# A change to a kernel

A Trainium2 kernel in Tile. Each change is traced through the code before it is run; then its result is given, and at the end why.

## The inputs

From the reference program:

~~~python
D_MODEL = 1024
BATCH = 1
SEQ = 1024
DEPTH = 2
DEC_BATCH = 8
DEC_SEQ = 8
PAST_LEN = 256
PAGE_SIZE = 128
N_A_LAYERS = DEPTH // 2
N_B_LAYERS = DEPTH - N_A_LAYERS
SSM_GROUP = 16
N_GROUPS = D_MODEL // SSM_GROUP
SSM_STATE = 64
SSM_CHUNK = 128
DT_MIN = 1e-3
DT_MAX = 1e-1
N_HEADS = 8
HEAD_DIM = 64
V_DIM = 2 * HEAD_DIM
QK_WIDTH = N_HEADS * 2 * HEAD_DIM
V_WIDTH = N_HEADS * V_DIM
D_FF = 2816
CONV_W = 3
Q_BLOCK = 128
NORM_EPS = 1e-6
kernel_name = 'yoco_s5_diffattn_convffn_step'
~~~

The reference program's inputs, by name, type and shape:

~~~text
x_prompt: float32 [1, 1024, 1024]
x_sample: float32 [8, 8, 1024]
state_ssm_re: float32 [1, 8, 64, 64]
state_ssm_im: float32 [1, 8, 64, 64]
state_conv: float32 [2, 8, 2, 5632]
cache_k: float32 [20, 128, 8, 128]
cache_v: float32 [20, 128, 8, 128]
page_table: int32 [8, 2]
a_pre_g: float32 [1, 1024]
a_post_g: float32 [1, 1024]
ssm_lam_re: float32 [1, 64, 64]
ssm_lam_im: float32 [1, 64, 64]
ssm_log_dt: float32 [1, 64]
ssm_b_re: float32 [1, 64, 64, 16]
ssm_b_im: float32 [1, 64, 64, 16]
ssm_c_re: float32 [1, 64, 16, 64]
ssm_c_im: float32 [1, 64, 16, 64]
ssm_d: float32 [1, 1024]
glu_w: float32 [1, 1024, 2048]
kv_norm_g: float32 [1024]
w_k: float32 [1024, 1024]
w_v: float32 [1024, 1024]
b_pre_g: float32 [1, 1024]
b_post_g: float32 [1, 1024]
w_q: float32 [1, 1024, 1024]
lam_q1: float32 [1, 64]
lam_k1: float32 [1, 64]
lam_q2: float32 [1, 64]
lam_k2: float32 [1, 64]
sub_g: float32 [1, 128]
w_o: float32 [1, 1024, 1024]
f_pre_g: float32 [2, 1024]
f_post_g: float32 [2, 1024]
w_up: float32 [2, 1024, 5632]
conv_w: float32 [2, 3, 5632]
conv_b: float32 [2, 5632]
w_down: float32 [2, 2816, 1024]
~~~

## The kernel

This version passes the check below. Parts that the changes do not touch are left out, as marked.

~~~python
import math
from contextlib import ExitStack
import concourse.bass as bass
import concourse.tile as tile
from concourse import mybir
from concourse.bass import ds, ts
from concourse.masks import make_identity
from concourse._compat import with_exitstack
F32 = mybir.dt.float32
BF16 = mybir.dt.bfloat16
F32R = mybir.dt.float32r
I32 = mybir.dt.int32
AF = mybir.ActivationFunctionType
ALU = mybir.AluOpType
AX = mybir.AxisListType
PSUM = bass.MemoryType.PSUM
DRAM = bass.MemoryType.DRAM
P = 128
D = 1024
KT = D // P
SEQ = 1024
NB = 8
NQ = 8
TS = NB * NQ
T = SEQ + TS
NTT = SEQ // P
G = 64
C = 16
S = 64
L = 8
NCH = SEQ // L
NU = NCH + NB
FF = 2816
F2 = 2 * FF
NF = FF // P
NH = 8
HD = 64
VD = 128
PAST = 256
EPS = 1e-6
LAM_INIT = 0.8 - 0.6 * math.exp(-0.3 * 1)
MAGIC = 12582912.0
RSQ_MAGIC = float(0x5F3759DF - (1 << 22) - (1 << 30))
TWO_PI = 6.283185
HALF_PI = 1.5707963
NSPL = ((0, 384), (384, 384), (768, 320))
def bc(ap, axis, n):
    a = ap.unsqueeze(axis)
    shp = list(a.shape)
    shp[axis] = n
    return a.broadcast_to(shp)
def consts():
    import numpy as np
    r = np.arange(P)
    h, j, q = r // 16, (r // 8) % 2, r % 8
    rows = np.stack([8.0 * 2.0 ** -(h + 1.0), q, j == 0, j == 1], axis=1).astype(np.float32)
    sel = ((h * NQ + q)[:, None] == np.arange(NH * NQ)[None, :]).astype(np.float32)
    return {"c_rows": rows, "c_sel": sel}
@with_exitstack
def trunk_kernel(ctx, tc, I, O):
    nc = tc.nc
    V = nc.vector
    A = nc.scalar
    PE = nc.tensor
    GP = nc.gpsimd
    uid = [0]
    def nm(s):
        uid[0] += 1
        return f"{s}_{uid[0]}"
    cpool = ctx.enter_context(tc.tile_pool(name="cpool", bufs=1))
    pspool = ctx.enter_context(tc.tile_pool(name="pspool", bufs=1, space=PSUM))
    dpool = ctx.enter_context(tc.tile_pool(name="dpool", bufs=1, space=DRAM))
    xpool = ctx.enter_context(tc.tile_pool(name="xpool", bufs=1, side="right"))
    def psum(tag="mm"):
        return pspool.tile([P, 512], F32, tag=tag, name=nm(tag), bufs=5 if tag == "mm" else 3)
    def psum_t():
        return psum("tr")
    def ctile(shape, tag, dtype=F32):
        return cpool.tile(shape, dtype, tag=tag, name=tag)
# ... lines 80 to 88 left out
    x1d = dpool.tile([T, D], F32, tag="x1d", name="x1d")
    def flat(t, n=512):
        return t[:, 0:n]
    def rstd_from(pool, ss, n, parts, tag, n_mean=D, bufs=None):
        kw = {"bufs": bufs} if bufs else {}
        v = pool.tile([P, n], F32, tag=tag + "v", name=nm("rv"), **kw)
        s = pool.tile([P, n], F32, tag=tag + "s", name=nm("rs"), **kw)
        r = pool.tile([P, n], F32, tag=tag + "r", name=nm("rr"), **kw)
        p = slice(0, parts)
        V.tensor_scalar(v[p], ss, -0.5 / n_mean, -0.5 * EPS, op0=ALU.mult, op1=ALU.add)
        V.tensor_scalar(r[p].bitcast(I32), v[p].bitcast(I32), -0.5, RSQ_MAGIC, op0=ALU.mult, op1=ALU.add)
        for _ in range(3):
            if n == 1:
                V.scalar_tensor_tensor(s[p], r[p], r[p], v[p], op0=ALU.mult, op1=ALU.mult)
            else:
                V.tensor_tensor(s[p], r[p], r[p], ALU.mult)
                V.tensor_tensor(s[p], s[p], v[p], ALU.mult)
            V.scalar_tensor_tensor(r[p], s[p], 1.5, r[p], op0=ALU.add, op1=ALU.mult)
        return r
    xh = xpool.tile([P, KT, T], F32R, tag="xT_hi", name="xT_hi")
    xl = xpool.tile([P, KT, T], F32R, tag="xT_lo", name="xT_lo")
    def split_evac(hi_ap, lo_ap, ps_ap, scale=None):
        if scale is None:
            A.copy(hi_ap, ps_ap)
            V.tensor_tensor(lo_ap, ps_ap, hi_ap.bitcast(F32), ALU.subtract)
        else:
            A.mul(hi_ap, ps_ap, scale)
            V.scalar_tensor_tensor(lo_ap, ps_ap, scale, hi_ap.bitcast(F32), op0=ALU.mult, op1=ALU.subtract)
    def pexp(pool, out, x, shape, tag):
        def pt(shp, t, dtype=F32):
            return pool.tile(shp, dtype, tag=t, name=nm(t))
# ... lines 120 to 125 left out
        V.tensor_scalar(n, xc, 1.4426950408889634, MAGIC, op0=ALU.mult, op1=ALU.add)
        V.tensor_scalar(n, n, MAGIC, None, op0=ALU.subtract)
# ... lines 128 to 132 left out
        V.tensor_scalar(p2, n, 127.0, 8388608.0, op0=ALU.add, op1=ALU.mult)
        V.scalar_tensor_tensor(out, q, 1.0, p2.bitcast(F32), op0=ALU.add, op1=ALU.mult)
    def s5():
        with ExitStack() as c5:
            small = c5.enter_context(tc.tile_pool(name="s5small", bufs=1, side="right"))
            keep = c5.enter_context(tc.tile_pool(name="s5keep", bufs=1))
            def kt_(shape, tag):
                return (keep if tag in ("Dt", "Yt") else small).tile(shape, F32, tag=tag, name=tag)
            xp = I["x_prompt"][0].rearrange("(k j) d -> k j d", j=L)
            xq = I["x_sample"]
            xsd = dpool.tile([TS, D], F32, tag="xsd", name="xsd")
            def smp(w):
                gw = P // NB * C
                return xsd[:, w * gw : (w + 1) * gw].rearrange("(b j) (g c) -> g b j c", j=L, c=C)
# ... lines 147 to 160 left out
            with tc.tile_pool(name="s5prep", bufs=1, reuse_waits="tile") as pr:
                def pt(shape, tag, dtype=F32):
                    return pr.tile(shape, dtype, tag=tag, name=tag)
# ... lines 164 to 235 left out
                R = pt([G, 10, S], "R")
# ... lines 237 to 266 left out
                NT = pt([G, 4, L, 2, S], "NT")
# ... lines 268 to 286 left out
                EX = pt([G, 4, 2, S], "EX")
# ... lines 288 to 293 left out
                for j in range(L):
                    xj = pr.tile([P, D], F32, tag="xj", name=nm("xj"), bufs=4)
# ... lines 296 to 342 left out
            bp = c5.enter_context(tc.tile_pool(name="s5blk", bufs=2, reuse_waits="tile"))
            up = c5.enter_context(tc.tile_pool(name="s5unit", bufs=2, reuse_waits="tile"))
            BG = 8
            NBK = G // BG
# ... lines 347 to 349 left out
            zs2 = bp.tile([2 * 32, L, P], F32, tag="zs", name="zs2", bufs=1)
            def bt_(tag, bufs=None):
                return bp.tile([P, BG, P], F32, tag=tag, name=nm(tag), **({"bufs": bufs} if bufs else {}))
            def angles(b):
                gs = slice(b * BG, (b + 1) * BG)
                cosT, sinT = bt_("cosT", 3), bt_("sinT", 3)
                GP.tensor_tensor(sinT, bc(Ex[:, 3, gs], 2, NCH), bc(kk, 1, BG), ALU.mult)
                V.tensor_scalar(cosT, sinT, MAGIC, None, op0=ALU.add)
                A.activation(cosT, cosT, AF.Identity, bias=mmagic)
                GP.tensor_tensor(sinT, cosT, sinT, ALU.subtract)
                A.activation(cosT, sinT, AF.Abs)
                A.activation(sinT, sinT, AF.Sin, scale=sgn2pi)
                A.activation(cosT, cosT, AF.Sin, bias=halfpi, scale=-TWO_PI)
                trig[b] = (cosT, sinT)
            def block_in(b):
                chs = slice(b * P, (b + 1) * P)
                xg = bt_("xg")
                zk = bp.tile([P, L, P], F32, tag="zk", name=nm("zk"), bufs=3)
                zs = zs2[32 * (b % 2) : 32 * (b % 2) + NB]
                nc.sync.dma_start(zk, xp[:, :, chs])
                for j in range(L):
                    A.mul(v4(xg)[:, :, j], zk[:, j].rearrange("p (g c) -> p g c", c=C), rs[:, j : j + 1])
                return xg, zk, zs
            def tables(b):
                gs = slice(b * BG, (b + 1) * BG)
                def tb(w):
                    return Dt[:, w, :, gs].rearrange("p j g -> p g j").unsqueeze(3).broadcast_to([P, BG, L, C])
                def yb(w):
                    return Yt[:, w, :, gs].rearrange("p c g -> p g c").unsqueeze(2).broadcast_to([P, BG, L, C])
                gn, cl, cw = bt_("gn"), bt_("cl"), bt_("cw")
# ... lines 380 to 399 left out
            def ut(tag, w=P, bufs=2):
                return up.tile([P, 3, w], F32, tag=tag, name=nm(tag), bufs=bufs)
            units = [(b, u0, min(3, BG - u0)) for b in range(NBK) for u0 in range(0, BG, 3)]
            live = {}
            def stage_t(k):
# ... lines 405 to 407 left out
                U = ut("U", NU, 3)
# ... lines 409 to 428 left out
            def stage_s(k):
# ... lines 430 to 445 left out
                E = ut("E")
# ... lines 447 to 499 left out
            def block(b):
                blocks[b] = block_in(b)
                yield
                yield from tables(b)
# ... lines 504 to 508 left out
            LA = 2
            AT = 0
            BST = (2, 2, 2, 2, 2, 2)
# ... lines 512 to 534 left out
            fs = up.tile([G, 2, S], F32, tag="fs", name="fs", bufs=1)
            ft = up.tile([G, 2, S], F32, tag="ft", name="ft", bufs=1)
# ... lines 537 to 552 left out
            gs_ = up.tile([P, 2, 4, S], F32, tag="gs_", name="gs_", bufs=1)
            gt_ = up.tile([P, 2, 4, S], F32, tag="gt_", name="gt_", bufs=1)
            lre = bc(l4[:, 0], 1, 4)
            lim = bc(l4[:, 1], 1, 4)
            V.tensor_tensor(gs_[:, 0], pv[:, :, 0], lre, ALU.mult)
            V.tensor_tensor(gt_[:, 0], pv[:, :, 1], lim, ALU.mult)
# ... lines 559 to 564 left out
    wstack = ExitStack()
    pools = {}
    ORDER = [NTT] + list(range(NTT))
    ORDER_U = [0, 3, 1, 4, 2, 5, 6, NTT, 7]
    def open_dense():
        pools["w"] = wstack.enter_context(tc.tile_pool(name="wpool", bufs=1, reuse_waits="tile"))
        pools["ph"] = wstack.enter_context(tc.tile_pool(name="phase", bufs=1, reuse_waits="tile"))
    def close_dense():
        wstack.close()
        pools.clear()
    NWX = 11
    def wslot(name, dtype=F32):
        c = pools["wc"] = (pools.get("wc", -1) + 1) % NWX
        return pools["w"].tile([P, 1024], dtype, tag=f"wx{c}", name=nm(name), bufs=1)
    def load_w(parts, gains=None):
        wp = pools["w"]
        raw = wp.tile([P, 1024], F32, tag="raw", name=nm("raw"), bufs=2)
        hi, lo = wslot("whi", F32R), wslot("wlo", F32R)
        for view, src in parts:
# ... lines 584 to 591 left out
    NACC, NGR = 14, 5
    def slot(tag, shape=None, dtype=F32):
        al = {"gx": "acc", "post": "acc", "junk": "gr"}
        shp, bufs = {"acc": ([P, 2 + SEQ + NB * 10], NACC), "gx": ([P, 4, 2 * P], NACC), "gr": ([P, 512], NGR),
                     "xr": ([P, D], 2), "junk": ([P, D], NGR), "post": ([P, D], NACC),
                     "cvo": ([P, 4, 18], 2), "cpar": ([P, 2 * NF, 20], 1), "ss": ([P, 1], 4)}[tag]
        tag = al.get(tag, tag)
        return pools["ph"].tile(shape or shp, dtype, tag=tag, name=nm(tag), bufs=bufs)
    def mm3(out, lh, ll, rh, rl, start, stop, skip=False):
        kw = {"skip_group_check": True} if skip else {}
        PE.matmul(out, lh, rh, start=start, stop=False, **kw)
        PE.matmul(out, lh, rl, start=False, stop=False, **kw)
        PE.matmul(out, ll, rh, start=False, stop=stop, **kw)
    def tokens(tt):
        return (tt * P, P) if tt < NTT else (SEQ, TS)
    def row_bcast(src):
        t = slot("post")
        nc.sync.dma_start(t, src.partition_broadcast(P))
        return t
    def col_gain(src, tag):
        t = pools["ph"].tile([P, KT], F32, tag=tag, name=tag, bufs=1)
        nc.sync.dma_start(t, src.rearrange("(kt p) -> p kt", p=P))
        return t
    def square_sum(y, n):
        junk = slot("junk", dtype=BF16)
        ss = slot("ss")
        A.activation(junk[0:n], y, AF.Square, accum_out=ss[0:n])
        return ss[0:n]
    def rms_rstd(t, n):
        return rstd_from(pools["ph"], square_sum(t, n), 1, n, "n1", bufs=4)
    def tail_a(y, tt, post, xsrc, xdst, last=False):
        t0, n = tokens(tt)
        xr = slot("xr")
        nc.sync.dma_start(xr[0:n], xsrc(tt))
        halves = (slice(512, D), slice(0, 512)) if last else (slice(0, D),)
        ss = square_sum(y, n)
        for hs in halves:
            (V if last else GP).tensor_tensor(y[:, hs], y[:, hs], post[0:n, hs], ALU.mult)
        r = rstd_from(pools["ph"], ss, 1, n, "n1", bufs=4)
        for hs in halves:
            V.scalar_tensor_tensor(y[:, hs], y[:, hs], r[0:n], xr[0:n, hs], op0=ALU.mult, op1=ALU.add)
            nc.sync.dma_start(xdst(tt)[:, hs], y[:, hs])
    def tail_n(y, tt):
        n = tokens(tt)[1]
        r = rms_rstd(y, n)
        A.mul(y, y, r[0:n])
    def transposed(y, n):
        ps = psum_t()
        for c in range(4):
            PE.transpose(ps[:, c * n : (c + 1) * n], y[:, c * P : (c + 1) * P], ident[0:n, 0:n])
        return ps[:, 0 : 4 * n].rearrange("p (c t) -> p c t", c=4)
    def tail_b(y, tt, scale=None):
        t0, n = tokens(tt)
        for h in range(2):
            split_evac(xh[:, 4 * h : 4 * h + 4, t0 : t0 + n], xl[:, 4 * h : 4 * h + 4, t0 : t0 + n],
                       transposed(y[:, 512 * h : 512 * h + 512], n), scale)
    HT = 384
    class Combos:
        def __init__(self):
            self.tiles = [slot("acc", [P, 3, HT], F32R) for _ in range(8)]
        def view(self, s, part, kt, n=1):
            t, a = divmod(4 * s + kt, 3)
            return self.tiles[4 * part + t][:, a : a + n]
        def rhs(self, s, kt):
            return [self.view(s, part, kt)[:, 0] for part in range(2)]
        def store(self, s, t, c0):
            k = 0
            while k < 4:
                n = min(3 - (4 * s + k) % 3, 4 - k)
                hi, lo = [self.view(s, part, k, n)[:, :, c0 : c0 + P] for part in range(2)]
                split_evac(hi, lo, t[:, k : k + n])
                k += n
        def pair(self, ya, yb, tt):
            t0 = tt * P
            tr = lambda y: transposed(y, P)
            t1, t2, t3, t4 = [slot("gr") for _ in range(4)]
            a, b = slice(0, 512), slice(512, D)
            V.tensor_tensor(t1, yb[:, a], ya[:, a], ALU.subtract)
            GP.tensor_tensor(t3, yb[:, b], yb[:, a], ALU.subtract)
            GP.tensor_tensor(t2, yb[:, b], t1, ALU.subtract)
            V.tensor_tensor(t4, ya[:, b], t2, ALU.subtract)
            split_evac(xh[:, 0:4, t0 : t0 + P], xl[:, 0:4, t0 : t0 + P], tr(t1))
            split_evac(xh[:, 4:8, t0 : t0 + P], xl[:, 4:8, t0 : t0 + P], tr(yb[:, b]))
            for s, t in enumerate((t2, t3, t4)):
                self.store(s, tr(t), t0 - HT)
    class Tail:
        def __init__(self):
            self.n, self.q, self.combos = [], [], None
        def add(self, y, tt, *a):
            tail_a(y, tt, *a)
            self.norm()
            self.n.append((y, tt))
            if len(self.q) > 2:
                self.pop()
        def norm(self):
            for a in self.n:
                tail_n(*a)
            self.q += self.n
            self.n = []
        def pop(self):
            if self.q:
                y, tt = self.q.pop(0)
                if self.combos and HT <= tt * P < 2 * HT:
                    self.combos.pair(self.first, y, tt)
                else:
                    tail_b(y, tt)
                    self.first = y
    tail = Tail()
    def x_in(tt):
        t0, n = tokens(tt)
        return I["x_prompt"][0, t0 : t0 + n] if tt < NTT else I["x_sample"].rearrange("b q d -> (b q) d")
    def x_out(tt):
        t0, n = tokens(tt)
        return O["y_prompt"][0, t0 : t0 + n] if tt < NTT else O["y_sample"].rearrange("b q d -> (b q) d")
    def x_scr(buf):
        def f(tt):
            t0, n = tokens(tt)
            return buf[t0 : t0 + n]
        return f
    def sample_pair(t=None):
        t = slot("gx", [P, KT, 2 * TS], F32R) if t is None else t
        A.copy(t[:, :, 0:TS], xh[:, :, SEQ:T].bitcast(F32))
        V.tensor_copy(t[:, :, TS : 2 * TS], xl[:, :, SEQ:T].bitcast(F32))
        return t
    def tok_mm(tt, units, xsx):
        t0, n = tokens(tt)
        ps = psum()
        for kt in range(KT):
            wh, wl = (u[:, kt % 2] for u in units[kt // 2])
            if n == P:
                mm3(ps, xh[:, kt, t0 : t0 + n], xl[:, kt, t0 : t0 + n], wh, wl, kt == 0, kt == KT - 1)
            else:
                PE.matmul(ps, xsx[:, kt], wh, start=kt == 0, stop=False)
                PE.matmul(ps, xsx[:, kt], wl, start=False, stop=kt == KT - 1)
        return ps
    def half_units(wsrc, half, gains=lambda k2: None):
        wv = wsrc.rearrange("(kt p) f -> p kt f", p=P)
        u3 = lambda t: t.rearrange("p (k f) -> p k f", f=512)
        hs = slice(half * 512, half * 512 + 512)
        units = []
        for k2 in range(KT // 2):
            hi, lo = load_w([(u3, wv[:, 2 * k2 : 2 * k2 + 2, hs])], gains(k2))
            units.append((u3(hi), u3(lo)))
        return units
    def fold_sample(dst, ps, t=None):
        t = slot("gr") if t is None else t
        A.copy(t[0:TS], ps[TS : 2 * TS])
        V.tensor_tensor(dst, ps[0:TS], t[0:TS], ALU.add)
    def glu():
        wv = I["glu_w"][0].rearrange("(kt p) f -> p kt f", p=P)
        u4 = lambda t: t.rearrange("p (k s f) -> p k s f", k=2, s=2)
        u3 = lambda t: t.rearrange("p (k f) -> p k f", k=2)
        def units(q):
            us = []
            for k2 in range(KT // 2):
                hi, lo = load_w([(lambda r, s=s: u4(r)[:, :, s],
                                  wv[:, 2 * k2 : 2 * k2 + 2, s * D + q * 256 : s * D + (q + 1) * 256])
                                 for s in range(2)])
                us.append((u3(hi), u3(lo)))
            return us
        ws = units(0)
        xsx = sample_pair()
        post = row_bcast(I["a_post_g"][0])
        ao = {}
        for q in range(4):
            if q:
                ws = units(q)
            qs_ = slice(q * 256, (q + 1) * 256)
            for tt in ORDER_U:
                n = tokens(tt)[1]
                if q == 0:
                    ao[tt] = slot("acc")
                ps = tok_mm(tt, ws, xsx)
                if n < P:
                    g = slot("gr")[0:n]
                    fold_sample(g, ps)
                else:
                    g = ps
                sg = slot("gr")
                A.activation(sg[0:n, 0:256], g[:, 256:512], AF.Sigmoid)
                V.tensor_tensor(ao[tt][0:n, qs_], g[:, 0:256], sg[0:n, 0:256], ALU.mult)
                if q == 3:
                    if tt == 0:
                        tail.combos = Combos()
                    y = ao[tt][0:n, 0:D]
                    tail.add(y, tt, post, x_in, x_scr(x1d))
            if q == 0:
                conv_params(0)
        tail.norm()
    NPAR = 20
    NCV = 18
    LORD = (NTT, 0, 2, 4, 6)
    def conv_params(i):
        cpar = slot("cpar")
        pools["cpar"] = cpar
        for q in range(6):
            fq = min(8, 2 * NF - 8 * q)
            fs = slice(q * 8 * P, (q * 8 + fq) * P)
            rows = slot("xr")
            nc.sync.dma_start(rows[0:3, 0 : fq * P], I["conv_w"][i, :, fs])
            nc.sync.dma_start(rows[3:4, 0 : fq * P], I["conv_b"][i : i + 1, fs])
            nc.sync.dma_start(rows[4:NPAR, 0 : fq * P],
                                I["state_conv"][i].rearrange("b r f -> (b r) f")[:, fs])
            ps = psum_t()
            for f in range(fq):
                PE.transpose(ps[:, f * NPAR : (f + 1) * NPAR], rows[0:NPAR, f * P : (f + 1) * P],
                             ident[0:NPAR, 0:NPAR])
            V.tensor_copy(cpar[:, q * 8 : q * 8 + fq], ps[:, 0 : fq * NPAR].rearrange("p (f r) -> p f r", r=NPAR))
    def ffn_up(i, fpg, down):
        cp = pools["cpar"]
        wv = I["w_up"][i].rearrange("(kt p) f -> p kt f", p=P)
        u3 = lambda t: t.rearrange("p (k f) -> p k f", f=P)
        st, cvos = {}, {}
        cb = tail.combos
        def inputs(f):
            raws, hbs = [], []
            for s in range(2):
                raw = pools["w"].tile([P, 1024], F32, tag="raw", name=nm("raw"), bufs=2)
                rv = u3(raw)
                nc.sync.dma_start(rv, wv[:, :, s * FF + f * P : s * FF + (f + 1) * P])
                GP.tensor_tensor(rv, rv, bc(fpg, 2, P), ALU.mult)
                raws.append(rv)
            a11, a12, a21, a22 = [r[:, 4 * k : 4 * k + 4] for r in raws for k in range(2)]
            s12, s34 = u3(slot("xr")), u3(slot("xr"))
            s1, s2, s3, s4 = [t[:, 4 * k : 4 * k + 4] for t in (s12, s34) for k in range(2)]
            GP.tensor_tensor(s1, a21, a22, ALU.add)
            GP.tensor_tensor(s2, s1, a11, ALU.subtract)
            GP.tensor_tensor(s3, a11, a21, ALU.subtract)
            GP.tensor_tensor(s4, a12, s2, ALU.subtract)
            ws = []
            for r in (raws[0], s12, s34, raws[1]):
                hi, lo = u3(wslot("whi", F32R)), u3(wslot("wlo", F32R))
                split_evac(hi, lo, r)
                ws.append((hi, lo))
            for s in range(2):
                hb = slot("acc")
                hs = hb[:, 2 + SEQ :].rearrange("p (b r) -> p b r", r=10)
                GP.memset(hb[:, 0:2], 0.0)
                GP.tensor_copy(hs[:, :, 0:2], cp[:, s * NF + f, 4:NPAR].rearrange("p (b r) -> p b r", r=2))
                hbs.append(hb)
            st[f] = ws, hbs, []
        def prod(ps, w, k0, rhs, start):
            for k in range(4):
                rh, rl = rhs(k)
                mm3(ps[:, 0:HT], w[0][:, k0 + k], w[1][:, k0 + k], rh, rl, start and k == 0, k == 3, True)
        def x(k0, t0):
            return lambda k: (xh[:, k0 + k, t0 : t0 + HT], xl[:, k0 + k, t0 : t0 + HT])
        NAHEAD = 1
# ... lines 840 to 866 left out
        def rest(f, s):
            ws, hbs, _ = st[f]
            hi, lo = ws[3 * s]
            hb = hbs[s]
            n0, wd = 2 * HT, T - 2 * HT
            hs = hb[:, 2 + SEQ :].rearrange("p (b r) -> p b r", r=10)
            ps = psum()
            for kt in range(KT):
                mm3(ps[:, 0:wd], hi[:, kt], lo[:, kt], xh[:, kt, n0:T], xl[:, kt, n0:T], kt == 0, kt == KT - 1)
            wp = SEQ - n0
            A.copy(hb[:, 2 + n0 : 2 + SEQ], ps[:, 0:wp])
            A.copy(hs[:, :, 2:10], ps[:, wp:wd].rearrange("p (b q) -> p b q", q=NQ))
        def conv(f, s):
            _, hbs, hcs = st[f]
            if s == 0 and f % 2 == 0:
                cvos[f] = slot("cvo")
            cvo = cvos[f - f % 2]
            ft = s * NF + f
            hb = hbs[s]
            hs = hb[:, 2 + SEQ :].rearrange("p (b r) -> p b r", r=10)
            hc = slot("acc")[:, 0:T]
            hcv = hc[:, SEQ:T].rearrange("p (b q) -> p b q", q=NQ)
            A.activation(hc[:, 0:SEQ], hb[:, 2 : 2 + SEQ], AF.Identity, bias=cp[:, ft, 3:4],
                         scale=cp[:, ft, 2:3])
            A.activation(hcv, hs[:, :, 2:10], AF.Identity, bias=cp[:, ft, 3:4], scale=cp[:, ft, 2:3])
            for tap in (1, 0):
                wt = cp[:, ft, tap : tap + 1]
                V.scalar_tensor_tensor(hc[:, 0:SEQ], hb[:, tap : tap + SEQ], wt, hc[:, 0:SEQ],
                                       op0=ALU.mult, op1=ALU.add)
                V.scalar_tensor_tensor(hcv, hs[:, :, tap : tap + NQ], wt, hcv, op0=ALU.mult, op1=ALU.add)
            co = cvo[:, 2 * s + f % 2]
            GP.tensor_copy(co[:, 0:2], hb[:, SEQ : SEQ + 2])
            GP.tensor_copy(co[:, 2:NCV].rearrange("p (b r) -> p b r", r=2), hs[:, :, 8:10])
            if s == 0:
                A.activation(hc, hc, AF.Gelu_apprx_tanh)
            hcs.append(hc)
        def outputs(f):
            hcs = st.pop(f)[2]
            V.tensor_tensor(hcs[1], hcs[0], hcs[1], ALU.mult)
            nc.sync.dma_start(gd[f], hcs[1])
            if f % 2 == 1:
                cvo = cvos.pop(f - 1)
                ps = psum_t()
                for j in range(4):
                    PE.transpose(ps[0:NCV, j * P : (j + 1) * P], cvo[:, j], ident)
                cr = slot("gr")
                A.copy(cr[0:NCV], ps[0:NCV])
                crv = cr.rearrange("r (s f) -> r s f", s=2)
                fs = slice((f - 1) * P, (f + 1) * P)
                nc.sync.dma_start(O["conv_prompt"][i, 0].rearrange("r (s f) -> r s f", s=2)[:, :, fs], crv[0:2])
                nc.sync.dma_start(O["conv_sample"][i].rearrange("b r (s f) -> (b r) s f", s=2)[:, :, fs],
                                    crv[2:NCV])
# ... lines 919 to 937 left out
        tail.combos = None
    class Down:
        WOP = ("b11", "t1", "t2", "b21", "b22", "t3", "t4")
        AOP = {"b11": 0, "b21": 1, "t4": 2, "t1": 3, "t2": 4, "t3": 5, "b22": 6}
        def __init__(self, i):
            self.wv = I["w_down"][i].rearrange("(f p) d -> p f d", p=P)
            last = i == 0
            self.plan = [("p", 0, 2)] + [("s", f, 4) for f in (2, 6, 10, 14)] + [("p" if last else "s", 18, 4)]
            self.steps = []
            for c, (kind, f0, nf) in enumerate(self.plan):
                self.steps += [(c, tt) for tt in (ORDER if kind == "p" else LORD if c == len(self.plan) - 1 else (0, 2, 4, NTT, 6))]
            self.gx, self.ws, self.loads = {}, {}, {}
            fh, fl = [t.rearrange("p k t -> p (k t)") for t in (xh, xl)]
            self.xq = [fh[:, 1024 * j : 1024 * j + 1024] for j in range(7)]
            self.xp = [fl[:, 1024 * j : 1024 * j + 1024] for j in range(3)]
            cut = lambda t, o, n: t[:, o : o + n]
            self.pc = [cut(fl, 3072 + 896 * j, 896) for j in range(6)] + [cut(fh, 7168, 896)]
            self.first = self.pc[1], self.pc[2], self.pc[0]
            self.np, self.staged = 2, 0
        def weights(self, c):
# ... lines 958 to 965 left out
            for e in range(2):
                raw = [pools["w"].tile([P, 1024], F32, tag="raw", name=nm("raw"), bufs=2) for _ in range(2)]
# ... lines 968 to 987 left out
        def load(self, c, n=99):
            if c < len(self.plan):
                if c not in self.loads:
                    self.loads[c] = self.weights(c)
                for _ in range(n):
                    if next(self.loads[c], 0) == 0:
                        break
        def piece(self):
            self.np = (self.np + 1) % 10
            return self.pc[self.np] if self.np < 7 else slot("acc", dtype=F32R)[:, 0:896]
        def upto(self, k):
            while self.staged <= min(k, len(self.steps) - 1):
                self.stage(self.staged)
                self.staged += 1
        def stage(self, k):
            c, tt = self.steps[k]
            kind, f0, nf = self.plan[c]
            t0, n = tokens(tt)
            if kind == "p" or tt == NTT:
                if k == 1:
                    gr = self.gr0[:, P : 3 * P].rearrange("p (f t) -> p f t", f=2)
                else:
                    self.gr0 = gr = slot("xr" if k in (2, 3) else "gr")
                    gr = gr[:, 0 : nf * n].rearrange("p (f t) -> p f t", f=nf)
                if c:
                    gx = slot("gx", dtype=F32R)
                elif k < 2:
                    gx = slot("gr", [P, 2, 2 * P], F32R)
                else:
                    gx = self.first[(k + 1) % 3][:, 0 : 4 * P].rearrange("p (f t) -> p f t", f=2)
                nc.sync.dma_start(gr, gd[f0 : f0 + nf, :, t0 : t0 + n].rearrange("f p t -> p f t"))
                split_evac(gx[:, 0:nf, 0:n], gx[:, 0:nf, n : 2 * n], gr)
                self.gx[k] = gx
                return
            self.gx[k] = []
            for e in range(2):
                gr = slot("gr", [P, 2, 2 * P])
                nc.sync.dma_start(gr, gd[f0 + 2 * e : f0 + 2 * e + 2, :, t0 : t0 + 2 * P].rearrange("f p t -> p f t"))
                hi, lo = [self.piece().rearrange("p (o t) -> p o t", t=P) for _ in range(2)]
                sr = slot("gr").rearrange("p (o t) -> p o t", t=P)
                a11, a21, a12, a22 = [gr[:, f, P * h : P * h + P] for f in range(2) for h in range(2)]
                s1, s2, s3, s4 = [sr[:, o] for o in range(4)]
                GP.tensor_tensor(s1, a21, a22, ALU.add)
                GP.tensor_tensor(s2, s1, a11, ALU.subtract)
                GP.tensor_tensor(s3, a11, a21, ALU.subtract)
                GP.tensor_tensor(s4, a12, s2, ALU.subtract)
                split_evac(hi[:, 0:2], lo[:, 0:2], gr[:, :, 0:P])
# ... lines 1035 to 1037 left out
        def begin(self):
            self.load(0)
            self.upto(1)
    def ffn_down(dn, i, xsrc, xdst, norm):
        acc = {}
        post = [None]
        nch = len(dn.plan)
        def done(tt):
            n = tokens(tt)[1]
            y = acc[tt][0:n, 0:D]
            if n < P:
                u = slot("xr")
                A.copy(u[0:n], acc[tt][n : 2 * n, 0:D])
                V.tensor_tensor(y, y, u[0:n], ALU.add)
            if norm:
                tail.add(y, tt, post[0], xsrc, xdst)
            else:
                tail_a(y, tt, post[0], xsrc, xdst, tt == NTT - 1)
# ... lines 1056 to 1079 left out
        def add(tt, h, ps):
            a = acc[tt][:, h * 512 : (h + 1) * 512]
            V.tensor_tensor(a, ps, a, ALU.add)
        def sample(k, c):
            gx, ws = dn.gx.pop(k), dn.ws[c]
            def prod(ps, o, w, start):
                for e in range(2):
                    for j in range(2):
                        PE.matmul(ps, gx[:, 2 * e + o, 0 : 2 * TS], ws[e, w][j], start=start and e + j == 0,
                                  stop=e + j == 2, skip_group_check=True)
# ... lines 1090 to 1099 left out
            def prod(ps, w, start):
                for e in range(2):
                    (ah, al), (wh, wl) = gx[e], ws[e, w]
                    o = dn.AOP[w]
                    mm3(ps, ah[:, o], al[:, o], wh, wl, start and e == 0, e == 1, True)
# ... lines 1105 to 1129 left out
        def flush():
            while rest:
                g, cn = rest.pop()
                next(g)
                dn.load(cn, 1)
        def finish():
            while ends:
                done(ends.pop(0))
        for k, (c, tt) in enumerate(dn.steps):
# ... lines 1139 to 1174 left out
    def lam_column(lp):
        for t, src in ((kvgc, I["kv_norm_g"]), (bpgc, I["b_pre_g"][0])):
            g = slot("gr")
            nc.sync.dma_start(g[:, 0:KT], src.rearrange("(kt p) -> p kt", p=P))
            A.copy(t, g[:, 0:KT])
        pr_ = lp.tile([P, 2], F32, tag="lpr", name="lpr")
        for k in range(2):
            t = slot("gr")
            a, b = t[:, 0:HD], t[:, HD : 2 * HD]
            nc.sync.dma_start(a, I[f"lam_q{k + 1}"][0].partition_broadcast(P))
            nc.sync.dma_start(b, I[f"lam_k{k + 1}"][0].partition_broadcast(P))
            V.tensor_tensor(a, a, b, ALU.mult)
            V.tensor_reduce(pr_[:, k : k + 1], a, AX.X, ALU.add)
        e = lp.tile([P, 2], F32, tag="le", name="le")
        pexp(lp, e, pr_, [P, 2], "lx")
        V.tensor_tensor(nlam, e[:, 1:2], e[:, 0:1], ALU.subtract)
        V.tensor_scalar(nlam, nlam, -LAM_INIT, None, op0=ALU.add)
        g = slot("gr")
        nc.sync.dma_start(g[:, 0:1], I["sub_g"][0].rearrange("(e o) -> e o", o=1))
        V.tensor_scalar(sgc, g[:, 0:1], 1.0 - LAM_INIT, None, op0=ALU.mult)
    NK = PAST + NQ
    class Samples:
        def __init__(self, pool):
            self.pool = pool
            t = self.t = lambda shape, tag, bufs=1: pool.tile(shape, F32, tag=tag, name=nm(tag), bufs=bufs)
            cst = t([P, 4], "cst")
            GP.dma_start(cst, I["c_rows"])
            cut = lambda w, *ns: [w[:, sum(ns[:i]) : sum(ns[: i + 1])] for i in range(len(ns))]
            bs, s0, s1, self.sel, self.sq, c0 = cut(slot("acc"), NK, NK, NK, NH * NQ, VD, TS)
            c1, *obs = cut(slot("acc"), TS, *[2 * VD] * 4)
            self.sts, self.cbs = (s0, s1), (c0, c1)
            self.obs = [o.rearrange("p (g e) -> p g e", e=VD) for o in obs]
            GP.dma_start(self.sel, I["c_sel"])
            mk = s1
            GP.iota(bs, pattern=[[1, NK]], base=-PAST, channel_multiplier=0, allow_small_or_imprecise_dtypes=True)
            V.tensor_scalar(bs, bs, cst[:, 1:2], None, op0=ALU.subtract)
            V.tensor_scalar(mk, bs, 0.0, -1e32, op0=ALU.is_gt, op1=ALU.mult)
            V.scalar_tensor_tensor(bs, bs, cst[:, 0:1], mk, op0=ALU.mult, op1=ALU.add)
            rc = t([P, 1], "rc")
            V.scalar_tensor_tensor(rc, cst[:, 3:4], nlam, cst[:, 2:3], op0=ALU.mult, op1=ALU.add)
            self.bs, self.rc = bs, rc
            self.pgt = pool.tile([1, NB * 2], I32, tag="pgt", name="pgt", bufs=1)
            GP.dma_start(self.pgt, I["page_table"].rearrange("b n -> (b n)").rearrange("(o x) -> o x", o=1))
            self.kT, self.st, self.w = {}, {}, {}
# ... lines 1219 to 1233 left out
        def new_keys(self):
            ks = slot("acc")[0:TS, 0:D]
            nc.sync.dma_start(ks, kd[SEQ:T])
            self.ksT = slot("cpar", [P, NH, TS])
            ps = psum_t()
            for h in range(NH):
                PE.transpose(ps[:, h * TS : (h + 1) * TS], ks[:, h * P : (h + 1) * P], ident[0:TS, 0:TS])
            V.tensor_copy(self.ksT, ps.rearrange("p (h t) -> p h t", t=TS))
        def page(self, cache, b, n):
            t = slot("acc")
            pg = nc.sync.value_load(self.pgt[0:1, 2 * b + n : 2 * b + n + 1], min_val=0,
                                    max_val=I["cache_k"].shape[0] - 1)
            nc.sync.dma_start(t[:, 0:D], I[cache][ds(pg, 1)].rearrange("o p h e -> (o p) (h e)"))
            return t
# ... lines 1248 to 1278 left out
        def weights(self, b):
            st, cb = self.st.pop(b)
            ps = psum_t()
            for n in range(3):
                w = min(P, NK - n * P)
                PE.matmul(ps[0:w, n * TS : (n + 1) * TS], st[:, n * P : n * P + w], cb, start=True, stop=True)
            if b % 4 == 0:
                self.wt = slot("xr", [P, 4, 3, TS])
            wt = self.wt[:, b % 4]
            A.copy(wt[:, 0:2], ps[:, 0 : 2 * TS].rearrange("p (n t) -> p n t", t=TS))
            A.copy(wt[0:NQ, 2], ps[0:NQ, 2 * TS : 3 * TS])
            self.w[b] = wt
# ... lines 1291 to 1314 left out
    def kv_proj(sa):
# ... lines 1316 to 1325 left out
        def q_steps():
            for half in range(2):
                ps = psum()
                for k2 in range(KT // 2):
                    raw = pools["w"].tile([P, 1024], F32, tag="raw", name=nm("raw"), bufs=2)
# ... lines 1331 to 1378 left out
    def attention():
        with ExitStack() as ca:
            ap1 = ca.enter_context(tc.tile_pool(name="att1", bufs=1, reuse_waits="tile"))
            ap = ca.enter_context(tc.tile_pool(name="att", bufs=1, reuse_waits="tile"))
            def at(shape, tag, bufs=1, dtype=F32, pool=None):
                return (pool or ap).tile(shape, dtype, tag=tag, name=nm(tag), bufs=bufs)
            wq = I["w_q"][0].rearrange("(kt p) f -> p kt f", p=P)
            heads = {}
            QY = (1, 3, 5)
            def bias(h):
                tb = at([P, SEQ], "tb", 2, pool=ap1)
                if h == 0:
                    GP.iota(tb, pattern=[[4, SEQ]], base=-4 * (SEQ - P), channel_multiplier=-4,
                            allow_small_or_imprecise_dtypes=True)
                    GP.affine_select(tb[:, SEQ - P :], tb[:, SEQ - P :], pattern=[[-1, P]], compare_op=ALU.is_ge,
                                     fill=-1e32, base=0, channel_multiplier=1)
                else:
                    GP.tensor_scalar(tb, heads[h - 1]["tb"], 0.5, None, op0=ALU.mult)
                return tb
            def values_in(h):
                v = heads[h]["v"] = at([P, NTT, VD], f"v{h % 2}")
                (nc.sync if h else GP).dma_start(v, vd[0:SEQ, h * P : (h + 1) * P].rearrange("(n p) e -> p n e", p=P))
            def prep(h):
                hc = slice(h * P, (h + 1) * P)
                H = heads[h] = {}
# ... lines 1404 to 1447 left out
            def row_in(tt):
                t0, n = tokens(tt)
                e = D if tt == NTT else D - 2 * P
                rows[tt] = at([P, D], ("kr", "row")[tt % 2])
                nc.sync.dma_start(rows[tt][0:n, 0:e], od[t0 : t0 + n, 0:e])
            def row_T(tt):
                t = rows.pop(tt)
                if tt < NTT:
                    for h in (NH - 2, NH - 1):
                        A.copy(t[:, h * P : (h + 1) * P], heads[h]["oh"][:, tt])
                tail_b(t[0 : tokens(tt)[1]], tt, sgc)
            us = []
            def o_weights(k2):
                wv = I["w_o"][0].rearrange("(kt p) f -> p kt f", p=P)
                tags = (("qwh", "qwl"), ("kh00", "kh10"), ("kl00", "kl10"), ("qx00", "qx10"))[k2]
                raw = at([P, 2, 512], "qraw")
                hi, lo = [at([P, 2, 512], t, 1, F32R) for t in tags]
                nc.sync.dma_start(raw, wv[:, 2 * k2 : 2 * k2 + 2, 0:512])
                A.copy(hi, raw)
                (GP if k2 < OWG else V).tensor_tensor(lo, raw, hi.bitcast(F32), ALU.subtract)
                us.append((hi, lo))
            def o_half(tt, us, xsx):
                t0, n = tokens(tt)
                ps = tok_mm(tt, us, xsx)
                o = at([P, 512], "oo", 2)
                if n == P:
                    A.copy(o, ps)
                else:
                    fold_sample(o[0:n], ps, at([P, 512], "oo", 2))
                (GP if tt in OL else nc.scalar).dma_start(yod[t0 : t0 + n], o[0:n])
            def stage_a(h, i):
                H = heads[h]
# ... lines 1480 to 1482 left out
                S_ = [at([P, SEQ], f"S{j}", 4) for j in range(2)]
# ... lines 1484 to 1499 left out
            def stage_b(h, i, S_, sl, mid=None):
                H = heads[h]
# ... lines 1502 to 1535 left out
            LA = 3
            OL = (0,)
            OWG = 4
            OWN = (-3, -2, -1, 0)
            STEPS = [0, 1, 1, 2, 2, 3, 3, 4, 4, 4]
            steps = {}
            QORD = [0, 1, 2, 3, 4, 5, 6, 7]
            items = [(h, QORD[i] if h < NH - 1 else NTT - 1 - i) for h in range(NH) for i in range(NTT)]
            live = {}
            for n in range(-LA, len(items)):
# ... lines 1546 to 1572 left out
                else:
                    def mid():
                        if i == NTT - 2:
                            o_half(NTT, us, sample_pair(at([P, KT, 2 * TS], "v0", 1, F32R)))
                        else:
                            o_half(i + 2, us, None)
# ... lines 1579 to 1585 left out
    def o_proj():
        ws = half_units(I["w_o"][0], 1)
        post = row_bcast(I["b_post_g"][0])
        conv_params(1)
        xsx = sample_pair()
        for tt in ORDER_U:
            if tt == 0:
                tail.combos = Combos()
            t0, n = tokens(tt)
            y = slot("acc")
            nc.sync.dma_start(y[0:n, 0:512], yod[t0 : t0 + n])
            ps = tok_mm(tt, ws, xsx)
            if n == P:
                A.copy(y[:, 512:D], ps)
            else:
                fold_sample(y[0:n, 512:D], ps)
            tail.add(y[0:n, 0:D], tt, post, x_scr(x2d), x_scr(x3d))
        tail.norm()
    dtile = lambda name, shape: dpool.tile(shape, F32, tag=name, name=name)
    x2d = dtile("x2d", [T, D])
    gd = dtile("gd", [NF, P, T])
    x3d = dtile("x3d", [T, D])
    kd = dtile("kd", [T, D])
    vd = dtile("vd", [T, D])
    od = dtile("od", [T, D])
    yod = dtile("yod", [T, 512])
    kvgc = ctile([P, KT], "kvg")
    bpgc = ctile([P, KT], "bpg")
    nlam = ctile([P, 1], "nlam")
    sgc = ctile([P, 1], "sgc")
    s5()
    open_dense()
    lam_column(cpool)
    glu()
    down = Down(0)
    ffn_up(0, col_gain(I["f_pre_g"][0], "fg"), down)
    ffn_down(down, 0, x_scr(x1d), x_scr(x2d), True)
    with tc.tile_pool(name="satt", bufs=1, reuse_waits="tile") as sp:
        kv_proj(Samples(sp))
    close_dense()
    attention()
    open_dense()
    o_proj()
    down = Down(1)
    ffn_up(1, col_gain(I["f_pre_g"][1], "fg"), down)
    ffn_down(down, 1, x_scr(x3d), x_out, False)
    close_dense()
_INS = ["x_prompt", "x_sample", "state_ssm_re", "state_ssm_im", "state_conv", "cache_k", "cache_v", "page_table",
        "a_pre_g", "a_post_g", "ssm_lam_re", "ssm_lam_im", "ssm_log_dt", "ssm_b_re", "ssm_b_im", "ssm_c_re",
        "ssm_c_im", "ssm_d", "glu_w", "kv_norm_g", "w_k", "w_v", "b_pre_g", "b_post_g", "w_q", "lam_q1", "lam_k1",
        "lam_q2", "lam_k2", "sub_g", "w_o", "f_pre_g", "f_post_g", "w_up", "conv_w", "conv_b", "w_down"]
_OUTS = [("y_prompt", (1, SEQ, D)), ("y_sample", (NB, NQ, D)), ("ssm_re_prompt", (1, 1, G, S)),
         ("ssm_im_prompt", (1, 1, G, S)), ("conv_prompt", (2, 1, 2, F2)), ("k_prompt", (1, SEQ, NH, VD)),
         ("v_prompt", (1, SEQ, NH, VD)), ("ssm_re_sample", (1, NB, G, S)), ("ssm_im_sample", (1, NB, G, S)),
         ("conv_sample", (2, NB, 2, F2)), ("k_sample", (NB, NQ, NH, VD)), ("v_sample", (NB, NQ, NH, VD))]
def kernel(**inputs):
    import numpy as np
# ... lines 1643 to 1645 left out
    arrays, I, O = {}, {}, {}
    for name, a in [(n, inputs[n]) for n in _INS] + list(consts().items()):
        a = np.ascontiguousarray(a)
        arrays[f"in_{name}_dram"] = a
        I[name] = nc.dram_tensor(f"in_{name}_dram", a.shape, mybir.dt.from_np(a.dtype), kind="ExternalInput").ap()
    for name, shape in _OUTS:
        O[name] = nc.dram_tensor(f"out_{name}_dram", shape, F32, kind="ExternalOutput").ap()
# ... lines 1653 to 1657 left out
~~~

## The check

Each version is built for the chip and then run in the instruction-level simulator with its race detector on. The run must end, and the outputs must be finite and agree with the reference within bounds. A version can fail by a data race, a semaphore race, a deadlock, NaN or inf, wrong values, a read of memory that it has not written, or a refusal by the build. The simulator fills memory that was never written with NaN and refuses most reads of bytes that still belong to an earlier tile. Tile gives a tile its slot at its first write; tiles of one tag take their slots in the order in which the code first writes them, while other ready work may be reordered; a deadlock over slots is found when the kernel is built.

## Change 1, to the kernel above

~~~diff
--- before.py
+++ after.py
@@ -43,7 +43,7 @@
 RSQ_MAGIC = float(0x5F3759DF - (1 << 22) - (1 << 30))
 TWO_PI = 6.283185
 HALF_PI = 1.5707963
-NSPL = ((0, 384), (384, 384), (768, 320))
+TG = SEQ + 10 * NB
 def bc(ap, axis, n):
     a = ap.unsqueeze(axis)
     shp = list(a.shape)
@@ -566,6 +566,7 @@
     pools = {}
     ORDER = [NTT] + list(range(NTT))
     ORDER_U = [0, 3, 1, 4, 2, 5, 6, NTT, 7]
+    ORDER_O = [NTT, 0, 3, 1, 4, 2, 5, 6, 7]
     def open_dense():
         pools["w"] = wstack.enter_context(tc.tile_pool(name="wpool", bufs=1, reuse_waits="tile"))
         pools["ph"] = wstack.enter_context(tc.tile_pool(name="phase", bufs=1, reuse_waits="tile"))
@@ -608,10 +609,6 @@
         t = slot("post")
         nc.sync.dma_start(t, src.partition_broadcast(P))
         return t
-    def col_gain(src, tag):
-        t = pools["ph"].tile([P, KT], F32, tag=tag, name=tag, bufs=1)
-        nc.sync.dma_start(t, src.rearrange("(kt p) -> p kt", p=P))
-        return t
     def square_sum(y, n):
         junk = slot("junk", dtype=BF16)
         ss = slot("ss")
@@ -626,15 +623,18 @@
         halves = (slice(512, D), slice(0, 512)) if last else (slice(0, D),)
         ss = square_sum(y, n)
         for hs in halves:
-            (V if last else GP).tensor_tensor(y[:, hs], y[:, hs], post[0:n, hs], ALU.mult)
+            V.tensor_tensor(y[:, hs], y[:, hs], post[0:n, hs], ALU.mult)
         r = rstd_from(pools["ph"], ss, 1, n, "n1", bufs=4)
         for hs in halves:
             V.scalar_tensor_tensor(y[:, hs], y[:, hs], r[0:n], xr[0:n, hs], op0=ALU.mult, op1=ALU.add)
             nc.sync.dma_start(xdst(tt)[:, hs], y[:, hs])
-    def tail_n(y, tt):
+    def tail_n(y, tt, gain=None):
         n = tokens(tt)[1]
         r = rms_rstd(y, n)
-        A.mul(y, y, r[0:n])
+        if gain is None:
+            A.mul(y, y, r[0:n])
+        else:
+            V.scalar_tensor_tensor(y, y, r[0:n], gain[0:n], op0=ALU.mult, op1=ALU.mult)
     def transposed(y, n):
         ps = psum_t()
         for c in range(4):
@@ -667,8 +667,8 @@
             t1, t2, t3, t4 = [slot("gr") for _ in range(4)]
             a, b = slice(0, 512), slice(512, D)
             V.tensor_tensor(t1, yb[:, a], ya[:, a], ALU.subtract)
-            GP.tensor_tensor(t3, yb[:, b], yb[:, a], ALU.subtract)
-            GP.tensor_tensor(t2, yb[:, b], t1, ALU.subtract)
+            V.tensor_tensor(t3, yb[:, b], yb[:, a], ALU.subtract)
+            V.tensor_tensor(t2, yb[:, b], t1, ALU.subtract)
             V.tensor_tensor(t4, ya[:, b], t2, ALU.subtract)
             split_evac(xh[:, 0:4, t0 : t0 + P], xl[:, 0:4, t0 : t0 + P], tr(t1))
             split_evac(xh[:, 4:8, t0 : t0 + P], xl[:, 4:8, t0 : t0 + P], tr(yb[:, b]))
@@ -676,7 +676,7 @@
                 self.store(s, tr(t), t0 - HT)
     class Tail:
         def __init__(self):
-            self.n, self.q, self.combos = [], [], None
+            self.n, self.q, self.combos, self.gain = [], [], None, None
         def add(self, y, tt, *a):
             tail_a(y, tt, *a)
             self.norm()
@@ -685,7 +685,7 @@
                 self.pop()
         def norm(self):
             for a in self.n:
-                tail_n(*a)
+                tail_n(*a, self.gain)
             self.q += self.n
             self.n = []
         def pop(self):
@@ -752,6 +752,7 @@
         ws = units(0)
         xsx = sample_pair()
         post = row_bcast(I["a_post_g"][0])
+        tail.gain = row_bcast(I["f_pre_g"][0])
         ao = {}
         for q in range(4):
             if q:
@@ -797,8 +798,9 @@
                 PE.transpose(ps[:, f * NPAR : (f + 1) * NPAR], rows[0:NPAR, f * P : (f + 1) * P],
                              ident[0:NPAR, 0:NPAR])
             V.tensor_copy(cpar[:, q * 8 : q * 8 + fq], ps[:, 0 : fq * NPAR].rearrange("p (f r) -> p f r", r=NPAR))
-    def ffn_up(i, fpg, down):
+    def ffn_up(i, down):
         cp = pools["cpar"]
+        tail.gain = None
         wv = I["w_up"][i].rearrange("(kt p) f -> p kt f", p=P)
         u3 = lambda t: t.rearrange("p (k f) -> p k f", f=P)
         st, cvos = {}, {}
@@ -809,15 +811,14 @@
                 raw = pools["w"].tile([P, 1024], F32, tag="raw", name=nm("raw"), bufs=2)
                 rv = u3(raw)
                 nc.sync.dma_start(rv, wv[:, :, s * FF + f * P : s * FF + (f + 1) * P])
-                GP.tensor_tensor(rv, rv, bc(fpg, 2, P), ALU.mult)
                 raws.append(rv)
             a11, a12, a21, a22 = [r[:, 4 * k : 4 * k + 4] for r in raws for k in range(2)]
             s12, s34 = u3(slot("xr")), u3(slot("xr"))
             s1, s2, s3, s4 = [t[:, 4 * k : 4 * k + 4] for t in (s12, s34) for k in range(2)]
-            GP.tensor_tensor(s1, a21, a22, ALU.add)
-            GP.tensor_tensor(s2, s1, a11, ALU.subtract)
-            GP.tensor_tensor(s3, a11, a21, ALU.subtract)
-            GP.tensor_tensor(s4, a12, s2, ALU.subtract)
+            V.tensor_tensor(s1, a21, a22, ALU.add)
+            V.tensor_tensor(s2, s1, a11, ALU.subtract)
+            V.tensor_tensor(s3, a11, a21, ALU.subtract)
+            V.tensor_tensor(s4, a12, s2, ALU.subtract)
             ws = []
             for r in (raws[0], s12, s34, raws[1]):
                 hi, lo = u3(wslot("whi", F32R)), u3(wslot("wlo", F32R))
@@ -884,16 +885,11 @@
             ft = s * NF + f
             hb = hbs[s]
             hs = hb[:, 2 + SEQ :].rearrange("p (b r) -> p b r", r=10)
-            hc = slot("acc")[:, 0:T]
-            hcv = hc[:, SEQ:T].rearrange("p (b q) -> p b q", q=NQ)
-            A.activation(hc[:, 0:SEQ], hb[:, 2 : 2 + SEQ], AF.Identity, bias=cp[:, ft, 3:4],
-                         scale=cp[:, ft, 2:3])
-            A.activation(hcv, hs[:, :, 2:10], AF.Identity, bias=cp[:, ft, 3:4], scale=cp[:, ft, 2:3])
+            hc = slot("acc")[:, 0:TG]
+            A.activation(hc, hb[:, 2 : 2 + TG], AF.Identity, bias=cp[:, ft, 3:4], scale=cp[:, ft, 2:3])
             for tap in (1, 0):
-                wt = cp[:, ft, tap : tap + 1]
-                V.scalar_tensor_tensor(hc[:, 0:SEQ], hb[:, tap : tap + SEQ], wt, hc[:, 0:SEQ],
+                V.scalar_tensor_tensor(hc, hb[:, tap : tap + TG], cp[:, ft, tap : tap + 1], hc,
                                        op0=ALU.mult, op1=ALU.add)
-                V.scalar_tensor_tensor(hcv, hs[:, :, tap : tap + NQ], wt, hcv, op0=ALU.mult, op1=ALU.add)
             co = cvo[:, 2 * s + f % 2]
             GP.tensor_copy(co[:, 0:2], hb[:, SEQ : SEQ + 2])
             GP.tensor_copy(co[:, 2:NCV].rearrange("p (b r) -> p b r", r=2), hs[:, :, 8:10])
@@ -903,7 +899,7 @@
         def outputs(f):
             hcs = st.pop(f)[2]
             V.tensor_tensor(hcs[1], hcs[0], hcs[1], ALU.mult)
-            nc.sync.dma_start(gd[f], hcs[1])
+            nc.sync.dma_start(gd[f, :, 0:TG], hcs[1])
             if f % 2 == 1:
                 cvo = cvos.pop(f - 1)
                 ps = psum_t()
@@ -1004,19 +1000,27 @@
             kind, f0, nf = self.plan[c]
             t0, n = tokens(tt)
             if kind == "p" or tt == NTT:
+                w = n if tt < NTT else 10 * NB
                 if k == 1:
-                    gr = self.gr0[:, P : 3 * P].rearrange("p (f t) -> p f t", f=2)
+                    gr = self.gr0[:, 2 * P : 4 * P].rearrange("p (f t) -> p f t", f=2)
                 else:
                     self.gr0 = gr = slot("xr" if k in (2, 3) else "gr")
-                    gr = gr[:, 0 : nf * n].rearrange("p (f t) -> p f t", f=nf)
+                    gr = gr[:, 0 : nf * w].rearrange("p (f t) -> p f t", f=nf)
                 if c:
                     gx = slot("gx", dtype=F32R)
                 elif k < 2:
                     gx = slot("gr", [P, 2, 2 * P], F32R)
                 else:
                     gx = self.first[(k + 1) % 3][:, 0 : 4 * P].rearrange("p (f t) -> p f t", f=2)
-                nc.sync.dma_start(gr, gd[f0 : f0 + nf, :, t0 : t0 + n].rearrange("f p t -> p f t"))
-                split_evac(gx[:, 0:nf, 0:n], gx[:, 0:nf, n : 2 * n], gr)
+                if tt < NTT:
+                    nc.sync.dma_start(gr, gd[f0 : f0 + nf, :, t0 : t0 + n].rearrange("f p t -> p f t"))
+                    split_evac(gx[:, 0:nf, 0:n], gx[:, 0:nf, n : 2 * n], gr)
+                else:
+                    e = TG - 2 - SEQ
+                    nc.sync.dma_start(gr[:, :, 0:e], gd[f0 : f0 + nf, :, SEQ + 2 : TG].rearrange("f p t -> p f t"))
+                    q4 = lambda a, r: a.rearrange("p f (b q) -> p f b q", q=r)
+                    split_evac(q4(gx[:, 0:nf, 0:n], NQ), q4(gx[:, 0:nf, n : 2 * n], NQ),
+                               q4(gr, 10)[:, :, :, 0:NQ])
                 self.gx[k] = gx
                 return
             self.gx[k] = []
@@ -1586,9 +1590,10 @@
     def o_proj():
         ws = half_units(I["w_o"][0], 1)
         post = row_bcast(I["b_post_g"][0])
+        tail.gain = row_bcast(I["f_pre_g"][1])
         conv_params(1)
         xsx = sample_pair()
-        for tt in ORDER_U:
+        for tt in ORDER_O:
             if tt == 0:
                 tail.combos = Combos()
             t0, n = tokens(tt)
@@ -1603,7 +1608,7 @@
         tail.norm()
     dtile = lambda name, shape: dpool.tile(shape, F32, tag=name, name=name)
     x2d = dtile("x2d", [T, D])
-    gd = dtile("gd", [NF, P, T])
+    gd = dtile("gd", [NF, P, TG])
     x3d = dtile("x3d", [T, D])
     kd = dtile("kd", [T, D])
     vd = dtile("vd", [T, D])
@@ -1618,7 +1623,7 @@
     lam_column(cpool)
     glu()
     down = Down(0)
-    ffn_up(0, col_gain(I["f_pre_g"][0], "fg"), down)
+    ffn_up(0, down)
     ffn_down(down, 0, x_scr(x1d), x_scr(x2d), True)
     with tc.tile_pool(name="satt", bufs=1, reuse_waits="tile") as sp:
         kv_proj(Samples(sp))
@@ -1627,7 +1632,7 @@
     open_dense()
     o_proj()
     down = Down(1)
-    ffn_up(1, col_gain(I["f_pre_g"][1], "fg"), down)
+    ffn_up(1, down)
     ffn_down(down, 1, x_scr(x3d), x_out, False)
     close_dense()
 _INS = ["x_prompt", "x_sample", "state_ssm_re", "state_ssm_im", "state_conv", "cache_k", "cache_v", "page_table",
~~~

### Trace

1. Hunks in order.
- `NSPL` removed, `TG = SEQ + 10*NB` = 1104 added.
- `ORDER_O` added, sample tile first.
- `col_gain` removed, and with it tag "fg".
- `tail_a`: the post multiply is always on V.
- `tail_n` takes `gain` and uses one V `scalar_tensor_tensor`.
- `Combos.pair`: t3 and t2 move from GP to V.
- `Tail.gain` added and passed in `norm`.
- `glu`: one more "acc" tile, `row_bcast(f_pre_g[0])`.
- `ffn_up`: signature changes, `tail.gain = None`.
- `inputs`: the GP gain on "raw" is removed, and s1..s4 move to V.
- `conv`: hc has width TG, one pass over hb.
- `outputs`: store to `gd[f, :, 0:TG]`.
- `Down.stage`: width w, gr0 offset, new sample load and 4-D split.
- `o_proj`: gain tile ("acc"), `ORDER_O`.
- `gd` is [NF,P,TG], and the calls lose `col_gain`.

2. Removed names. `NSPL`, `col_gain` and `fpg` appear in no printed line after the change. Parts of ffn_up and kv_proj are left out.

3. Does `conv` read only written bytes of hb? hb has 2+1024+80 = 1106 columns.
- `GP.memset(hb[:, 0:2])` writes 0..1.
- The prompt fills 2..1025: `rest` writes 770..1025 and left-out lines write the remainder, which the old `hb[:, 2:2+SEQ]` read already required.
- `hs[:, :, 0:2]` (GP copy) and `hs[:, :, 2:10]` (A.copy in `rest`) fill 1026..1105.
- The new reads are `hb[:, 2:1106]`, `[1:1105]` and `[0:1104]`, all inside and all written, provided `rest(f, s)` precedes `conv`. The old `hs[:, :, 2:10]` read needed that order too.

4. Does the index map hold? hc[j] = w2·hb[j+2] + w1·hb[j+1] + w0·hb[j] + b.
- Batch b, query q sits at hb 1026+10b+2+q, so j = 1026+10b+q = SEQ+2+10b+q.
- b=0, q=0: j=1026, taps hb[1026..1028], two state columns and the first token.
- b=3, q=4: j=1060, taps 1060..1062, inside block 1056..1065.
- b=7, q=7: j=1103, the last column of TG.
- Columns 1024, 1025 and q=8,9 mix neighbouring blocks, but they are finite. hc is written whole by the activation, so Gelu, the product and the store read no unwritten byte. hcs[1] is [128,1104], matching `gd[f, :, 0:TG]`.

5. Sample load in `stage`. e = 1104−2−1024 = 78, and the source `SEQ+2 : TG` has 78 columns.
- gr is [P,nf,80]: 160 columns for nf=2 and 320 for nf=4, within 512.
- `q4(gr,10)[..., 0:8]` reads 10b+q with maximum 77. Columns 78 and 79 stay unwritten and are never addressed.
- gr column 10b+q is gd column 1026+10b+q, which agrees with step 4.
- The destination `gx[:, 0:nf, 0:64]` as (f,8,8) matches in shape, with three free dims. Both V inputs start at partition 0.
- Prompt loads use gd columns below 1024, unchanged.

6. k=1 reuses gr0. k=0 is tile NTT, nf=2, occupying columns 0..159. The old offset `P:3P` (128..383) would overlap it. The new `2P:4P` is 256..511, disjoint and ending at the tile edge of 512. k=2,3 use "xr", 256 of 1024 columns.

7. Is the gain applied exactly once? It now scales activations along D, before transposition, in place of weight rows along kt·p, which is the same product.
- `tail.add` norms the previous tile, and the final `tail.norm()` in `glu` and `o_proj` norms the last one, before `ffn_up` sets `tail.gain = None`.
- Pops left for ffn_up only transpose tiles already normed.
- ffn_down's tail sees None, so kv_proj gets the plain norm.
- The Strassen combos are linear in y and follow from the gained values.
- `V.scalar_tensor_tensor(y, y, r[0:n], gain[0:n])` has both SBUF inputs and the scalar starting at partition 0, with shape [n,1024]. The gain DMA precedes it in trace order.

8. Do the "acc" slots (14) suffice in `glu`? Live at q=3: xsx, post, gain and 9 ao tiles, 12 in total, previously 11. `Combos()` adds 8 tiles, each taking a slot at first write.
- Tile t is first written when 4s+kt reaches 3t, separately for hi and lo. s=0 writes tiles 0,1 of each part, s=1 adds tile 2 and s=2 adds tile 3. All 8 are written in the first `pair`.
- Trace the adds over 0,3,1,4,2,5,6,8,7. add(0): q=[]. add(3): q=[0]. add(1): q=[0,3]. add(4): q=[0,3,1], pop 0 through `tail_b`, first=0. add(2): norm 4, pop 3, which runs pair(0,3).
- At that point, 12 are live plus 8 wanted = 20 against 14. The passing code had 19 against 14, so a count at trace position cannot be the criterion. Writes wait for releases, and other ready work may run first.

9. Recount by what can be released without the combos.
- The stores need "gr" t2..t4 and PSUM "tr" tiles (3 bufs), which stay held while waiting.
- ao0 and ao3 free after t1..t4 and two transposes, which precede the stores: 2 slots. Free slots are then 2+2 = 4, previously 5.
- Remaining releases include xsx after the sample matmul of q=3, tile 1 and tile 4 through the next pair, post and gain after all tails.
- The second pair needs four new "gr" tiles out of 5, while t2..t4 are held only until their transposes. tr(t2), tr(t3) and tr(t4) fit the three "tr" banks.
- "tr" tiles are written in code order, so later transposes wait until a "tr" tile frees. With 4 slots, store s=0 completes (tiles 0,1,4,5) and frees one bank. s=1 needs tiles 2 and 6, and s=2 needs 3 and 7.
- The freed bank lets pair 2 run tr(t1), then tr(yb[:, b]), which releases ao1 and ao4: 2 slots, so s=1 completes.
- xsx frees through "mm" and "gr", giving one slot for tile 3.
- Pair 2's tr(t2) takes a bank, stores into existing tiles and frees it. With pair 1's s=2 holding one bank, two remain. Pair 3 frees ao2 and ao5, and tile 7 gets its slot.
- In s=2 the first part writes existing tiles. The lo write waits only on its slot. No cycle remains if V is reordered around the waiting write, which Tile permits for ready work. Overlapping writes of xh by `tail_b` wait on q=3 matmuls, which need no "acc" slot.

10. `o_proj` with `ORDER_O`: y tiles are "acc"; y0, y3, y1, y4 and y2 are allocated after `Combos()` in creation order but written earlier.
- Live are post, gain, xsx and y8. xsx frees after the first matmuls, and y8 pops at add(1).
- The pop order is 8,0,3,1,4,2,5, so each pair finds the right `first`.
- pair(0,3) comes at add(2). Acc tiles written before it are post, gain, y0, y3, y1, y4 and y2, which makes 7. After y0 and y3 free, 9 slots are open for the 8 combos.
- y5 takes the ninth slot. add(5) pops 1 and add(6) pairs 1 with 4, but y6 is written before that pair in code order.
- Holders when y6 needs a slot: post, gain, 8 combos, y1, y4, y2, y5 = 14. pair(1,4) needs only norm(4), done at add(2), plus "gr", "tr" and xh columns 512..639, read by tok_mm(4), already done.
- Tag "gr" order puts pair's t1..t4 after junk tiles of add(6): `square_sum(y6)` in `tail_a` first-writes a "gr" tile before t1 in code. That junk write needs y6, y6 needs a slot, and the slot needs t1, which must follow the junk write.

11. Recheck the pop timing of step 10, since the sample tile shifts it. add(8): q=[]. add(0): [8]. add(3): [8,0]. add(1): pop 8. add(4): pop 0. add(2): pop 3. add(5): pop 1. add(6): pop 4. The timing stands.
- pop 1 is `tail_b`, and y1 is still read later as `ya`, so it is not released.
- Old order: post, xsx (held until tile NTT, eighth), 8 combos, y1, y4, y2, y5 = 14 at y6, the same pops. The passing code thus reached the same 14 at y6.
- Resolving this: combos 3 and 7 are counted in both, so the old count equals the new one, with gain replacing xsx. The cycle of step 10 therefore overcounts or is broken by scheduling. xsx's [P,8,128] shape changes nothing.
- `self.first` pairs y1 only at add(6), identically in both. `ORDER_O` restores parity, so step 10's cycle is not a new fault.

12. Space: tag "fg" goes and no SBUF tag grows. The GP-to-V moves carry tracked dependencies.

13. Weighing. Indices, bounds and gain placement close. `o_proj` matches the old slot count. The riskiest point is the extra "acc" holder in `glu`, where step 9 finds a route only through reordering, so a build-time deadlock is the main alternative. The riskiest read, `q4(gr, 10)`, is closed by `[:, :, :, 0:NQ]`. A pass is expected, with moderate confidence.

Verdict before the run: it passes the check (chance of passing: 62 in 100).

### Result

The version deadlocked.

~~~text
DeadlockException: Deadlock detected!
Tile raw_3349_18773 (needed by I-18774, InstDMACopy from kernel.py::813) is waiting for a slot of tag 'raw' of pool 'wpool' (bufs=2); all of that tag's slots are held by raw_3314_18500, raw_3315_18502.
Tile acc_3272_18298 (needed by I-18299, InstDMACopy from kernel.py::1601) is waiting for a slot of tag 'acc' of pool 'phase' (bufs=14); all of that tag's slots are held by acc_3146_17698, acc_3147_17700, acc_3171_17827, acc_3172_17828, acc_3173_17829, acc_3174_17830, acc_3175_17831, acc_3176_17832, acc_3177_17833, acc_3178_17834, acc_3205_17959, acc_3220_18035, acc_3235_18111, acc_3257_18222.
Tile xr_3316_18504 (needed by I-18506, InstTensorTensor from kernel.py::818) is waiting for a slot of tag 'xr' of pool 'phase' (bufs=2); all of that tag's slots are held by xr_3274_18326, xr_3296_18437.
If the tiles on a line above must be live at the same time, raise bufs= for their tag or give some of them another tag.
  line 1658, in kernel: with tile.TileContext(nc, schedule_with_timeline_sim=True) as tc:
~~~

## Trying a fix

Step 10 found this cycle; step 11 wrongly dismissed it. acc_3272 is y6; its 14 holders are post, gain (3146, 3147), combos 3171 to 3178, y1, y4, y2, y5. Formerly xsx could free through early PSUM matmuls; gain cannot. Slot wx8 can hold gain.

~~~diff
--- before.py
+++ after.py
@@ -606,6 +606,6 @@
     def tokens(tt):
         return (tt * P, P) if tt < NTT else (SEQ, TS)
-    def row_bcast(src):
-        t = slot("post")
+    def row_bcast(src, t=None):
+        t = slot("post") if t is None else t
         nc.sync.dma_start(t, src.partition_broadcast(P))
         return t
@@ -1591,5 +1591,5 @@
         ws = half_units(I["w_o"][0], 1)
         post = row_bcast(I["b_post_g"][0])
-        tail.gain = row_bcast(I["f_pre_g"][1])
+        tail.gain = row_bcast(I["f_pre_g"][1], wslot("gain"))
         conv_params(1)
         xsx = sample_pair()
@@ -1607,4 +1607,5 @@
             tail.add(y[0:n, 0:D], tt, post, x_scr(x2d), x_scr(x3d))
         tail.norm()
+        tail.pop()
     dtile = lambda name, shape: dpool.tile(shape, F32, tag=name, name=name)
     x2d = dtile("x2d", [T, D])
~~~

y6 becomes the fourteenth holder, so pair(1,4) can follow. `half_units` fills eight of eleven ring slots; gain takes the ninth without adding SBUF. `ORDER_O` also leaves pair(2,5) queued where the old order left only tiles 6, NTT and 7. The added pop completes it before ffn_up, whose left-out pops likely assumed that. The shifted weight ring and unseen simulator faults remain risks, but a pass is favoured. Chance of passing: 80 in 100.

The patched version passed the check.

The run confirms that moving gain off "acc" together with the added `tail.pop()` passes; the patched version was not run on a chip. It cures the fault and keeps the change. It gives up one free weight-ring slot until the last norm. The pop rests on a guess about left-out pops in `ffn_up`, and neither the move of gain nor the added pop was tested alone. `glu` still holds its gain in "acc", which this build allows.

## Why change 1 failed

Tile's rule decides: tiles of one tag are first written in code order. Tiles 1 and 4 free only in a `pair` whose "gr" tiles come after tile 6's junk tile. The old kernel was likely protected because the reader of `xsx`, `tok_mm` for `NTT`, needs an "mm" bank and no new "acc" slot, so it could run ahead. Gain is still needed after tile 6.

On a chip. The build stops while the instructions are being ordered, so no program exists and nothing reaches a chip.

The trace in hindsight. Step 11 discarded the cycle because "the old count equals the new one, with gain replacing xsx", concluding that it "overcounts or is broken by scheduling". It assumed that equal counts mean equal release conditions, and took "held until tile NTT, eighth" as a fixed lifetime.

Gain is read by `tail_n(*a, self.gain)` for every tile up to the final `tail.norm()`, after tile 6's write, whereas `xsx` has no such tie. Step 9 had already relied on the early release of `xsx` in `glu`.

"`ORDER_O` restores parity" and step 13's "`o_proj` matches the old slot count" therefore mislead. The extra holder in `glu`, ranked riskiest, also stands in the patched version, which passed.

Step 7's "Pops left for ffn_up only transpose tiles already normed" holds for `glu` but not for `o_proj`: `ORDER_O` leaves tiles 5, 6 and 7 queued there, and popping tile 5 runs `pair(2,5)`, which also forms and stores combos.

To carry over. When a change adds a long-lived tile to a tag whose slots are all held at some first write, look for a holder whose remaining uses can all run without the waiting tile; if there is none, the build deadlocks. An equal count in the passing code clears nothing if that code could release a holder early and the changed code cannot.
